# Rescheduling the hand-over from the mixer projection units to the delta-rule loop: level products inside the last unit, a delayed final z gate, and respread substitution rows

A Trainium2 kernel in raw Bass, reviewed for correctness before it was run.

## The reference

~~~python
import jax, jax.numpy as jnp
from jax import lax
import numpy as np
D_MODEL = 1024
BATCH = 1
SEQ = 128
DEPTH = 1
DEC_BATCH = 1
DEC_SEQ = 512
PAST_LEN = 128
GRID_W = 64
CONV_WIDTH = D_MODEL // 2
DN_HEADS = 4
DN_DK = (D_MODEL // 2) // DN_HEADS
DN_DV = (D_MODEL // 2) // DN_HEADS
DN_KEY = DN_HEADS * DN_DK
DN_VAL = DN_HEADS * DN_DV
CHUNK = 64
D_FF = 2816
N_MOD = 9
EPS = 1e-6
PROJ_DIM = 3 * CONV_WIDTH + 2 * DN_KEY + 2 * DN_VAL + 4 * DN_HEADS
SPLITS = [CONV_WIDTH, 2 * CONV_WIDTH, 3 * CONV_WIDTH,
          3 * CONV_WIDTH + 2 * DN_KEY + DN_VAL,
          3 * CONV_WIDTH + 2 * DN_KEY + 2 * DN_VAL]
kernel_name = "hybrid_conv_gdn_macaron_diffusion_step"
def _rmsnorm(x, g):
    xf = x.astype(jnp.float32)
    y = xf * lax.rsqrt(jnp.mean(xf * xf, axis=-1, keepdims=True) + EPS)
    return (y * g.astype(jnp.float32)).astype(x.dtype)
def _l2norm(x):
    return x * lax.rsqrt(jnp.sum(x * x, axis=-1, keepdims=True) + EPS)
def _conv3(x, w):
    zeros = jnp.zeros_like(x[:, :1])
    prev = jnp.concatenate([zeros, x[:, :-1]], axis=1)
    nxt = jnp.concatenate([x[:, 1:], zeros], axis=1)
    return prev * w[0] + x * w[1] + nxt * w[2]
def _swiglu(h, w_in, w_out):
    a, b = jnp.split(h @ w_in, 2, axis=-1)
    return (jax.nn.silu(a) * b) @ w_out
def _gated_delta(q, k, v, beta, g, s0):
    B, L, H, DK = q.shape
    n = L // CHUNK
    to_c = lambda t: t.reshape(B, n, CHUNK, H, -1).transpose(1, 0, 3, 2, 4)
    to_s = lambda t: t.reshape(B, n, CHUNK, H).transpose(1, 0, 3, 2)
    qc, kc, vc = to_c(q * (DK ** -0.5)), to_c(k), to_c(v)
    bc = to_s(beta)
    gc = jnp.cumsum(to_s(g), axis=-1)
    tril = jnp.tril(jnp.ones((CHUNK, CHUNK), bool))
    strict = jnp.tril(jnp.ones((CHUNK, CHUNK), bool), -1)
    diff = gc[..., :, None] - gc[..., None, :]
    decay = jnp.where(tril, jnp.exp(jnp.where(tril, diff, 0.0)), 0.0)
    kb = kc * bc[..., None]
    lmat = jnp.where(strict, jnp.einsum('nbhcd,nbhed->nbhce', kb, kc) * decay, 0.0)
    eye = jnp.eye(CHUNK, dtype=jnp.float32)
    tmat = lax.linalg.triangular_solve(eye + lmat, jnp.broadcast_to(eye, lmat.shape),
                                       left_side=True, lower=True, unit_diagonal=True)
    u = tmat @ (vc * bc[..., None])
    wk = tmat @ (kb * jnp.exp(gc)[..., None])
    qk = jnp.where(tril, jnp.einsum('nbhcd,nbhed->nbhce', qc, kc) * decay, 0.0)
    qg = qc * jnp.exp(gc)[..., None]
    kg = kc * jnp.exp(gc[..., -1:] - gc)[..., None]
    g_last = jnp.exp(gc[..., -1])
    def step(s, inp):
        qg_i, kg_i, u_i, w_i, qk_i, gl_i = inp
        v_new = u_i - w_i @ s
        o = qg_i @ s + qk_i @ v_new
        s = s * gl_i[..., None, None] + jnp.einsum('bhcd,bhce->bhde', kg_i, v_new)
        return s, o
    s_fin, o = lax.scan(step, s0, (qg, kg, u, wk, qk, g_last))
    o = o.transpose(1, 0, 3, 2, 4).reshape(B, L, H, -1)
    return o, s_fin
def _mixer(h, w_in, conv_w, dn_conv_w, a_log, dt_bias, dn_norm, w_out, s0_fwd, s0_bwd, on_grid):
    B, L, _ = h.shape
    f32 = jnp.float32
    proj = h @ w_in
    cb, cc, ch, qkv, z, ab = jnp.split(proj, SPLITS, axis=-1)
    u = cc * ch
    if on_grid:
        rows = L // GRID_W
        u = _conv3(u.reshape(B, rows, GRID_W, CONV_WIDTH), conv_w).reshape(B, L, CONV_WIDTH)
    else:
        u = _conv3(u, conv_w)
    y_conv = cb * u
    qkv = jax.nn.silu(_conv3(qkv, dn_conv_w))
    q, k, v = jnp.split(qkv, [DN_KEY, 2 * DN_KEY], axis=-1)
    q = _l2norm(q.astype(f32).reshape(B, L, DN_HEADS, DN_DK))
    k = _l2norm(k.astype(f32).reshape(B, L, DN_HEADS, DN_DK))
    v = v.astype(f32).reshape(B, L, DN_HEADS, DN_DV)
    ab = ab.astype(f32).reshape(B, L, 4, DN_HEADS)
    A = jnp.exp(a_log.astype(f32))
    dtb = dt_bias.astype(f32)
    g_f = -A[0] * jax.nn.softplus(ab[:, :, 0] + dtb[0])
    beta_f = jax.nn.sigmoid(ab[:, :, 1])
    g_b = -A[1] * jax.nn.softplus(ab[:, :, 2] + dtb[1])
    beta_b = jax.nn.sigmoid(ab[:, :, 3])
    o_f, s_f = _gated_delta(q, k, v, beta_f, g_f, s0_fwd.astype(f32))
    rev = lambda t: t[:, ::-1]
    o_b, s_b = _gated_delta(rev(q), rev(k), rev(v), rev(beta_b), rev(g_b), s0_bwd.astype(f32))
    o = o_f + rev(o_b)
    o = _rmsnorm(o, dn_norm) * jax.nn.silu(z.astype(f32)).reshape(B, L, DN_HEADS, DN_DV)
    y_dn = o.reshape(B, L, DN_VAL).astype(h.dtype)
    out = jnp.concatenate([y_conv, y_dn], axis=-1) @ w_out
    return out, s_f.astype(h.dtype), s_b.astype(h.dtype)
def _layer(x, mod, s0_fwd, s0_bwd, on_grid, norm_ffn1, w_ffn1_in, w_ffn1_out, norm_mix, w_mix_in, conv_w,
           dn_conv_w, dn_a_log, dn_dt_bias, dn_norm, w_mix_out, norm_ffn2, w_ffn2_in, w_ffn2_out):
    sh1, sc1, gt1, sh2, sc2, gt2, sh3, sc3, gt3 = jnp.split(mod, N_MOD, axis=-1)
    h = _rmsnorm(x, norm_ffn1) * (1 + sc1) + sh1
    x = x + 0.5 * gt1 * _swiglu(h, w_ffn1_in, w_ffn1_out)
    h = _rmsnorm(x, norm_mix) * (1 + sc2) + sh2
    m, s_f, s_b = _mixer(h, w_mix_in, conv_w, dn_conv_w, dn_a_log, dn_dt_bias, dn_norm, w_mix_out,
                         s0_fwd, s0_bwd, on_grid)
    x = x + gt2 * m
    h = _rmsnorm(x, norm_ffn2) * (1 + sc3) + sh3
    x = x + 0.5 * gt3 * _swiglu(h, w_ffn2_in, w_ffn2_out)
    return x, s_f, s_b
def setup_inputs(seed: int = 0) -> dict:
    key = jax.random.key(seed)
    ks = jax.random.split(key, 24)
    nrm = lambda k, shape, s: jax.random.normal(k, shape, jnp.float32) * s
    gain = lambda k, shape: 1.0 + 0.02 * jax.random.normal(k, shape, jnp.float32)
    dt = jnp.exp(jax.random.uniform(ks[15], (DEPTH, 2, DN_HEADS), jnp.float32,
                                    np.log(1e-3), np.log(1e-1)))
    return {
        "x_prompt": nrm(ks[0], (BATCH, SEQ, D_MODEL), 1.0),
        "x_sample": nrm(ks[1], (DEC_BATCH, DEC_SEQ, D_MODEL), 1.0),
        "state_dn_fwd": nrm(ks[2], (DEC_BATCH, DEPTH, DN_HEADS, DN_DK, DN_DV), 1.0),
        "state_dn_bwd": nrm(ks[3], (DEC_BATCH, DEPTH, DN_HEADS, DN_DK, DN_DV), 1.0),
        "c": nrm(ks[4], (DEC_BATCH, D_MODEL), 1.0),
        "c_ctx": nrm(ks[5], (D_MODEL,), 1.0),
        "w_ada": nrm(ks[6], (DEPTH, D_MODEL, N_MOD * D_MODEL), 0.5 * D_MODEL ** -0.5),
        "b_ada": nrm(ks[7], (DEPTH, N_MOD * D_MODEL), 0.02),
        "norm_ffn1": gain(ks[8], (DEPTH, D_MODEL)),
        "w_ffn1_in": nrm(ks[9], (DEPTH, D_MODEL, 2 * D_FF), D_MODEL ** -0.5),
        "w_ffn1_out": nrm(ks[10], (DEPTH, D_FF, D_MODEL), D_FF ** -0.5),
        "norm_mix": gain(ks[11], (DEPTH, D_MODEL)),
        "w_mix_in": nrm(ks[12], (DEPTH, D_MODEL, PROJ_DIM), D_MODEL ** -0.5),
        "conv_w": nrm(ks[13], (DEPTH, 3, CONV_WIDTH), 3 ** -0.5),
        "dn_conv_w": nrm(ks[14], (DEPTH, 3, 2 * DN_KEY + DN_VAL), 3 ** -0.5),
        "dn_a_log": jnp.log(jax.random.uniform(ks[16], (DEPTH, 2, DN_HEADS), jnp.float32, 1.0, 16.0)),
        "dn_dt_bias": dt + jnp.log(-jnp.expm1(-dt)),
        "dn_norm": gain(ks[17], (DEPTH, DN_DV)),
        "w_mix_out": nrm(ks[18], (DEPTH, CONV_WIDTH + DN_VAL, D_MODEL), (CONV_WIDTH + DN_VAL) ** -0.5),
        "norm_ffn2": gain(ks[19], (DEPTH, D_MODEL)),
        "w_ffn2_in": nrm(ks[20], (DEPTH, D_MODEL, 2 * D_FF), D_MODEL ** -0.5),
        "w_ffn2_out": nrm(ks[21], (DEPTH, D_FF, D_MODEL), D_FF ** -0.5),
        "norm_final": gain(ks[22], (D_MODEL,)),
    }
def reference(x_prompt, x_sample, state_dn_fwd, state_dn_bwd, c, c_ctx, w_ada, b_ada, norm_ffn1, w_ffn1_in,
              w_ffn1_out, norm_mix, w_mix_in, conv_w, dn_conv_w, dn_a_log, dn_dt_bias, dn_norm, w_mix_out,
              norm_ffn2, w_ffn2_in, w_ffn2_out, norm_final):
    xp, xs = x_prompt, x_sample
    nb = xp.shape[0]
    zero_state = jnp.zeros((nb, DN_HEADS, DN_DK, DN_DV), jnp.float32)
    new_f, new_b = [], []
    for l in range(DEPTH):
        lw = (norm_ffn1[l], w_ffn1_in[l], w_ffn1_out[l], norm_mix[l], w_mix_in[l], conv_w[l], dn_conv_w[l],
              dn_a_log[l], dn_dt_bias[l], dn_norm[l], w_mix_out[l], norm_ffn2[l], w_ffn2_in[l], w_ffn2_out[l])
        mod_ctx = (jax.nn.silu(c_ctx) @ w_ada[l] + b_ada[l])[None, None, :]
        mod_lat = (jax.nn.silu(c) @ w_ada[l] + b_ada[l])[:, None, :]
        xp, sf, sb = _layer(xp, mod_ctx, zero_state, zero_state, False, *lw)
        new_f.append(sf)
        new_b.append(sb)
        xs, _, _ = _layer(xs, mod_lat, state_dn_fwd[:, l], state_dn_bwd[:, l], True, *lw)
    y_prompt = _rmsnorm(xp, norm_final)
    y_sample = _rmsnorm(xs, norm_final)
    new_state_dn_fwd = jnp.stack(new_f, axis=1)
    new_state_dn_bwd = jnp.stack(new_b, axis=1)
    return (y_prompt, y_sample, new_state_dn_fwd, new_state_dn_bwd)
_drawn_inputs = setup_inputs
def setup_inputs(seed=0):
    import zlib
    import numpy as np
    out = dict(_drawn_inputs(seed))
    spreads = {}
    factors = {'state_dn_bwd': 2.887,
     'norm_ffn1': 8.0,
     'dn_norm': 64.0,
     'norm_ffn2': 21.738,
     'norm_final': 7.935}
    for name, (base, spread) in spreads.items():
        noise = np.random.default_rng([zlib.crc32(name.encode()), seed]).standard_normal(out[name].shape)
        drawn = base * np.exp(spread * noise) if base else spread * noise
        out[name] = __import__('jax').numpy.asarray(drawn.astype(out[name].dtype))
    for name, factor in factors.items():
        out[name] = (out[name] * factor).astype(out[name].dtype)
    return out
~~~

## The kernel before

This version passed the check below.

Parts that the change does not touch are left out, as marked.

~~~python
from contextlib import ExitStack
import numpy as np
import concourse.bass as bass
from concourse import mybir
F32 = mybir.dt.float32
F32R = mybir.dt.float32r
BF16 = mybir.dt.bfloat16
ALU = mybir.AluOpType
ACT = mybir.ActivationFunctionType
P = 128
D = 1024
KD = D // P
TP, TS = 128, 512
T = TP + TS
TH = T // 2
NC = T // P
FF = 2816
CUT = 3
TCUT = CUT * P
KF = FF // P
KO = ((0, 8), (8, 15), (15, 22))
NP = (8, 4)
S0 = (0, KF - NP[0])
SE = (S0[1], S0[1] + KF - NP[1])
HEADS = 4
CW = D // 2
# ... lines 27 to 29 left out
NAB = 4 * HEADS
BS = 16
LEV0 = 4
LEVELS = 3
BPC = P // BS
GROUPS_DN = 2 * NC
HPL = BPC * (BS * P + BS)
PREP0 = 11
CONV0, Z_0 = 12, 24
GRID_W = 64
EPS = 1e-6
NEG = -1e30
U_F1I = 0
U_F1O = U_F1I + 2 * NP[0]
U_MI = U_F1O + 3 * KD
U_MO = U_MI + 28
U_F2I = U_MO + KD
U_F2O = U_F2I + 2 * NP[1]
U_END = U_F2O + 3 * KD + 3
U_IN, U_OUT = (U_F1I, U_F2I), (U_F1O, U_F2O)
A_F1I = 0
A_F1O = A_F1I + 2 * NP[0]
A_MI = A_F1O + KD
A_MO = A_MI + 28
A_F2I = A_MO + KD
A_F2O = A_F2I + 2 * NP[1]
A_IN, A_OUT = (A_F1I, A_F2I), (A_F1O, A_F2O)
R_CTX, R_C, R_N1, R_NM, R_N2, R_NF, R_CONV, R_DNC, R_DNN = 0, 8, 16, 24, 32, 40, 48, 60, 96
NROWS = 97
C_ID, C_TRI, C_LEV, C_BLK = 0, P, 3 * P, 3 * P + LEVELS * P
C_NEG = C_BLK + P
C_SUB = C_NEG + 2 * P
C_ROW = C_SUB + BS * BS
NCONST = C_ROW + 8
# ... lines 64 to 84 left out
def hybrid_layer(nc, x_prompt, x_sample, state_f, state_b, c, c_ctx, w_ada, b_ada, norm1, w1i, w1o, norm_mix,
# ... lines 86 to 88 left out
    with ctx:
        sem = lambda name: ctx.enter_context(nc.semaphore(name))
# ... lines 91 to 128 left out
        KB = 1024
# ... lines 130 to 136 left out
        ADA = 4
# ... lines 138 to 145 left out
        B = 4 * T
# ... lines 147 to 181 left out
        DT = per("DT")
# ... lines 183 to 194 left out
        NT = [NTa, one("NTb")]
# ... lines 196 to 204 left out
        W = per("W")
        QK, qg, ke = (per(n) for n in ("QK", "qg", "ke"))
        kg, VN, VD, Sa, Sb, Sc = (per(n) for n in ("kg", "VN", "VD", "Sa", "Sb", "Sc"))
        keep = lambda name, n: nc.dram_tensor(name, [NC, 2, n], F32).ap()
        d_lt = nc.dram_tensor("d_lt", [(NC + 1) // 2, 2 * HEADS * HPL], F32).ap()
        d_qk, d_qg, d_ke = keep("d_qk", P * CW), keep("d_qg", P * CW), keep("d_ke", P * CW)
        d_sel = nc.dram_tensor("d_sel", [(NC + 1) // 2, 2 * 4 * P * HEADS * BS], F32).ap()
# ... lines 212 to 227 left out
        GB = KF * B
# ... lines 229 to 236 left out
        VB = 4 * 4 * TH
        V = [{n: twin(f"{n}_{f}", [P, 4, TH], at_g + GB + 2 * VB * i, VB) for i, n in enumerate(names)}
# ... lines 239 to 253 left out
        ps = [ctx.enter_context(nc.psum_tensor(f"ps{i}", [P, 512], F32)) for i in range(8)]
        acc = [[ps[2 * s][:, 0:TH], ps[2 * s + 1][:, 0:TH]] for s in (0, 1, 3)]
        accw = [[ps[2 * s][:, 0:TH], ps[2 * s + 1][:, 0:TH + 2]] for s in (0, 1, 3)]
        PART = (slice(0, TH), slice(TH, T))
        PARTW = (slice(0, TH), slice(TH, T + 2))
# ... lines 259 to 264 left out
        WAB_IN, TRI_IN, LEV_IN, S_IN = 16 + 16, 16 + 80, 16 + 48, 16 + 16
# ... lines 266 to 318 left out
        GROUPS = ((0, 0, TP), (1, TP, T))
# ... lines 320 to 327 left out
        PIECES = ((0, 0, TP, 0, 0), (0, TP, TH, 1, TP), (1, 0, TH, 1, TH))
# ... lines 329 to 338 left out
        PREPARED = (0, 1, 4, 2, 3)
# ... lines 340 to 346 left out
        ODONE, EARLY = (0, 3, 2, 4, 1), 3
# ... lines 348 to 359 left out
        def _(sp):
# ... lines 361 to 490 left out
            for n in range(28):
                col = strip_col(n)
                load_w(U_MI + n, n % 2, w_mi_v[:, :, col:col + P], KD)
                if n == 1:
# ... lines 495 to 500 left out
                    sp.dma_start(sub["mask"][:, :, :], consts[:, C_SUB:C_SUB + BS * BS].rearrange(
                        "p (a b) -> p a b", a=BS)).then_inc(in_tri, 16)
                    sp.dma_start(gsm["adt"][:, 0:8], a_log.rearrange("a b h -> a (b h)").to_broadcast([P, 8])
                                 ).then_inc(in_tri, 16)
# ... lines 505 to 580 left out
        def _(pe):
            def unit(u, slot, kt, hi, lo, a_slot, start=True, stop=True, k0=0, h_wait=None, wide=True,
# ... lines 583 to 596 left out
                last.then_inc(mm_done, 1)
            def acc_wait(a_half, slot):
                if not (isinstance(a_half, int) and a_half == 0):
                    pe.wait_ge(acc_free[slot], a_half)
            def sum_squares(m):
                pe.wait_ge(ssq_rdy, KD * m)
# ... lines 603 to 705 left out
            def swiglu_in(i, u0, a0, after=(lambda: None, lambda: None)):
                for b in range(2):
                    acc_wait(a0 // 2 + i, b)
                    unit(u0 + 2 * i + b, b, KD, h_hi, h_lo, b)
                    after[b]()
# ... lines 711 to 733 left out
            def seven(f, s, q):
                X, Y, Z, W = xyzw[q]
# ... lines 736 to 738 left out
                if early:
                    acc_wait(A_OUT[f] // 2 - 2 + (1 if first else 2), 0)
                    pe.wait_ge(*tl_rdy(f, 4 if first else 6))
                else:
# ... lines 743 to 747 left out
                if early:
                    acc_wait(A_OUT[f] // 2 - 2 + (1 if first else 2), 1)
                else:
                    pe.wait_ge(*c21_rdy(s - 2))
# ... lines 752 to 782 left out
            def swiglu_out(u0, a0, g0, g_hi, g_lo, before=lambda j: None, after=lambda j: None, upto=KD):
                for j in range(upto):
                    s = j % 2
                    before(j)
                    acc_wait(a0 // 2 + j // 2, s)
                    for b, (k0, k1) in enumerate(KO):
                        unit(u0 + 3 * j + b, (3 * j + b) % 2, k1 - k0, g_hi, g_lo, s, start=b == 0, stop=b == 2, k0=k0,
# ... lines 790 to 853 left out
            x_bank, u_bank, t_bank = ps[3], ps[7], ps[0]
            def level_x(n, m):
                pe.wait_ge(*nt_rdy(n, m))
                if m == 0:
# ... lines 858 to 873 left out
                    pe.wait_ge(rc_rdy, 2 * n + m)
                for h in range(HEADS):
                    last = pe.matmul(hs(u_bank, h), Xm[:, h, :], (rc_of(n, m - 1) if m else Rc0)[:, h, :], start=True, stop=True)
                last.then_inc(tr_mm, 1)
            def turn_r(n, m):
                pe.wait_ge(re_rdy, 2 * n + m + 1)
                if n > 0 or m > 0:
                    pe.wait_ge(t_rdy, 2 * n + m)
                for h in range(HEADS):
                    last = pe.transpose(hs(t_bank, h), re_of(n, m)[:, h, :], ident[:, :])
                last.then_inc(tt_mm, 1)
            def first_levels(k):
                if k == 2:
                    level_tr(0, 0)
                if k == 5:
                    acc_wait(A_MO // 2, 0)
                    turn_r(0, 0)
            acc_wait(A_MI // 2, 0)
            unit(U_MI, 0, KD, h_hi, h_lo, 0, h_wait=lambda k: (h_rdy, KD + k + 1))
            sum_squares(1)
            acc_wait(A_MI // 2, 1)
            unit(U_MI + 1, 1, KD, h_hi, h_lo, 1)
            spread(1)
            for n in range(2, 28):
                if n == 2:
                    unit(U_MI + n, 0, KD, h_hi, h_lo, 2)
                else:
                    acc_wait(A_MI // 2 + n // 2, n % 2)
                    unit(U_MI + n, n % 2, KD, h_hi, h_lo, n % 2,
                         between=(lambda k: gate_sums() if k == 1 else None) if n == PREP0 else
# ... lines 904 to 934 left out
                    if g == 0:
                        products(0)
                if 0 <= g + 1 < GROUPS_DN:
                    row(*divmod(g + 1, 2))
                if n == 25:
                    tokens(0)
                if n == 26:
                    tokens(1)
                    for d in range(2):
                        pe.wait_ge(lt_rdy[d], NC)
                        pe.wait_ge(qk_rdy[d], NC)
                    level_x(0, 0)
            level_x(0, 1)
            def w_product(n, d, s_in):
                pe.wait_ge(in_ke[d], 16 * n)
                pe.wait_ge(s_rdy[d], n)
                if n == 1:
                    pe.wait_ge(in_s[d], S_IN)
                for h in range(HEADS):
                    last = pe.matmul(hs(bank[d][1], h), ke[d][:, h, :], s_in[:, h, :], start=True, stop=True)
                last.then_inc(w_mm[d], 1)
            def v_product(n, d):
                pe.wait_ge(wa_rdy, 2 * n + d + 1)
                pe.wait_ge(wc_rdy, 2 * n + d + 1)
                if n > 0:
# ... lines 960 to 1007 left out
            for n in range(-1, NC):
# ... lines 1009 to 1011 left out
                    pe.wait_ge(tok_evB, NC)
                if n >= 0:
                    for d in range(2):
                        v_product(n, d)
                if n == NC - 1:
                    o_squares(0)
                    for d in range(2):
                        for half in range(2):
                            o_product(n, d, half)
                    o_squares(1)
                if n < 0:
                    tokens(2)
                    acc_wait(A_MO // 2, 1)
                elif more:
                    level_tr(nx, 0)
                    s_product(n, 0)
                    turn_r(nx, 0)
                    s_product(n, 1)
                    level_x(nx, 1)
                    o_product(n, 0, 0)
                if more:
                    level_tr(nx, 1)
                    if n >= 0:
                        o_product(n, 0, 1)
                        w_product(nx, 0, s_of(nx, 0))
                    else:
                        tokens(3)
                    turn_r(nx, 1)
                    if n >= 0:
                        w_product(nx, 1, s_of(nx, 1))
                    else:
                        tokens(4)
                    level_x(nx, 2)
                    if n >= 0:
                        o_product(n, 1, 0)
                    level_tr(nx, 2)
                    if n >= 0:
                        o_product(n, 1, 1)
                    if nx < NC - 1:
                        level_x(nx + 1, 0)
            def pair_tile(k, wait=None, units=(0, 1)):
                if wait is not None:
                    pe.wait_ge(yl_rdy, wait)
                hi, lo = (yc_hi, yc_lo) if k < 4 else (yo_hi, yo_lo)
                for s in units:
# ... lines 1057 to 1091 left out
            for j in range(2, KD):
                if j > 2:
                    acc_wait(A_MO // 2 + j // 2, j % 2)
                mix_out(j)
            acc_wait(A_F2I // 2, 0)
            unit(U_F2I, 0, KD, h_hi, h_lo, 0, h_wait=lambda k: (h_rdy, 2 * KD + k + 1))
            sum_squares(2)
            acc_wait(A_F2I // 2, 1)
            unit(U_F2I + 1, 1, KD, h_hi, h_lo, 1, between=lambda k: spread(2) if k == 3 else None)
            unit(U_F2I + 2, 0, KD, h_hi, h_lo, 2)
            acc_wait(A_F2I // 2 + 1, 1)
            unit(U_F2I + 3, 1, KD, h_hi, h_lo, 1)
            for i in range(2, NP[1]):
# ... lines 1105 to 1129 left out
            swiglu_out(U_F2O, A_F2O, KF, g2_hi, g2_lo, banks_free(1), lambda j: turned(j - 1) if j > 0 else None, upto=KD - 1)
            acc_wait(A_F2O // 2 + 3, 1)
            for b, (k0, k1) in enumerate(KO):
                part(U_F2O + 3 * (KD - 1) + b, (KD - 1 + b) % 2, ps[2], 0, TCUT, k0, k1, b == 0, b == 2)
            turned(KD - 2)
            acc_wait(A_F2O // 2 + 4, 0)
            for b, (k0, k1) in enumerate(KO):
                part(U_F2O + 3 * KD + b, b % 2, ps[0], TCUT, T, k0, k1, b == 0, b == 2)
# ... lines 1138 to 1146 left out
        def _(act):
# ... lines 1148 to 1160 left out
            act.dma_start(vrow[R_DNC:R_DNC + 36, :],
                         dn_conv_w[0].rearrange("w (k p) -> (w k) p", p=P)).then_inc(in_vec, 16)
            act.dma_start(vrow[R_DNN:R_DNN + 1, :], dn_norm).then_inc(in_vec, 16)
            act.dma_start(brow[:, :], b_ada[0].rearrange("(k p) -> k p", p=P)).then_inc(in_vec, 16)
            for t in range(NC):
# ... lines 1166 to 1168 left out
            act.wait_ge(vec_tr, 1)
            nc.scalar.activation(vec[:, :], ps[0][:, 0:NROWS], ACT.Copy).then_inc(vec_rdy, 1)
            nc.scalar.activation(bada[:, :], ps[0][:, P:P + 9 * KD], ACT.Copy).then_inc(vec_rdy, 1)
            act.wait_ge(misc_set, 5)
            act.wait_ge(sq_rdy, NC)
            nc.scalar.activation(rms[:, :], rms[:, :], ACT.Sqrt, bias=eps[:, :], scale=1.0 / D).then_inc(rt_rdy, 1)
            act.wait_ge(vec_rdy, 2)
            nc.scalar.activation(ccol[:, :, 0:2], vec[:, 0:16].rearrange("p (i k) -> p k i", i=2), ACT.Silu
# ... lines 1177 to 1183 left out
            def ada_out(n, width, dst=ada_r):
                act.wait_ge(ada_mm, (2, 4, 8, 16, 24, 25, 26, 27)[n])
                if n > 0:
                    act.wait_ge(ada_tr, n)
                nc.scalar.activation(dst[:, 0:width], adap[:, 0:width], ACT.Copy).then_inc(ada_row, 1)
            def root(m):
                act.wait_ge(sum_mm, 2 * m)
                nc.scalar.activation(rms[:, :], ps[5][:, 2 * P:2 * P + NC], ACT.Sqrt, bias=eps[:, :], scale=1.0 / D
                                     ).then_inc(rt_rdy, 1)
            def spread_out(m):
                act.wait_ge(sum_mm, 2 * m + 1)
                nc.scalar.activation(rinv[:, 0:4 * P], ps[4][:, :], ACT.Copy)
                nc.scalar.activation(rinv[:, 4 * P:T], ps[5][:, 0:P], ACT.Copy).then_inc(r_rdy, 1)
            def gained_hi(m, k):
                act.wait_ge(gain_rdy, 1 + k // 4 if m == 0 else 3 + m)
# ... lines 1199 to 1212 left out
            def gate_in(i, a0, i0):
                act.wait_ge(acc_free[0], a0 // 2 + i + 1)
                for g, t0, t1 in GROUPS:
                    last = nc.scalar.activation(sa[:, t0:t1], sa[:, t0:t1], ACT.Silu, bias=sa[:, T + g:T + g + 1])
# ... lines 1217 to 1232 left out
            def part_hi(f, i, v, src):
                if i < 4:
                    act.wait_ge(*tsum(f, i))
                nc.scalar.activation(v[0][:, :, :], src, ACT.Copy).then_inc(vhi, 1)
            def next_hi(f, i):
                split_hi(U_IN[f] + i, i % 2, KD, (U_IN[f] + i) // 2)
# ... lines 1239 to 1249 left out
            def operand_hi(s, p, w, src):
                nc.scalar.activation(w[0][:, :], src, ACT.Copy).then_inc(oh_rdy, 1)
            def hi_a11(f, s, q, free):
                act.wait_ge(*free)
# ... lines 1254 to 1267 left out
            def seven(f, s, q, prep=True, before_c11=lambda: None):
                X, Y, Z, W = xyzw[q]
                first = isinstance(s, int) and s == S0[f]
                if not first:
                    act.wait_ge(*c12_rdy(s - 1))
                    nc.scalar.activation(c12, c12, ACT.Silu).then_inc(act_ev, 1)
                act.wait_ge(pr_done, 7 * s + 1)
                if not first:
                    act.wait_ge(*u2_rdy(s - 1))
                nc.scalar.activation(p1, X, ACT.Copy).then_inc(act_ev, 1)
                hi_last(f, s, q, ((mm_done, U_OUT[f]),) * 2 if first else ((pr_done, 7 * s - 1), (pr_done, 7 * s)))
                if first:
                    part_hi(f, 5, B21, hf[:, 4:KD, 0:TH])
                    part_hi(f, 6, B22, hf[:, 4:KD, TH:T])
                    for i in range(2):
                        act.wait_ge(*tl_rdy(f, 4))
                        nc.scalar.activation(B11[i][:, :, :], b11_g[i][:, :, :].bitcast(F32), ACT.Copy).then_inc(vhi, 1)
                if prep:
                    hi_a11(f, s + 1, 1 - q, (pr_done, 7 * s + 1))
                before_c11()
                act.wait_ge(pr_done, 7 * s + 5)
                act.wait_ge(*g_before(f, s))
                nc.scalar.activation(c11, X, ACT.Silu).then_inc(act_ev, 1)
                if prep:
                    hi_four(f, s + 1, 1 - q, (pr_done, 7 * s + 5))
            def halve_hi(f, k):
# ... lines 1294 to 1297 left out
                act.wait_ge(*g_made(f, k))
                nc.scalar.activation(g2_hi[:, k, :], g32[:, k, :], ACT.Copy).then_inc(gh_rdy, 1)
            def strassen(f):
                tail(f)
# ... lines 1302 to 1319 left out
                act.wait_ge(*c12_rdy(SE[f] - 1))
                nc.scalar.activation(c12, c12, ACT.Silu).then_inc(act_ev, 1)
                for k in range(9, 17):
                    halve_hi(f, k)
# ... lines 1324 to 1360 left out
            def split_mix(n):
                u = U_MI + n + 2
                if n < 26:
                    split_hi(u, n % 2, KD, u // 2)
            def tok(t):
                act.wait_ge(tok_tr, 2 * t + 1)
                if t == 0:
                    act.wait_ge(st_lt, 16 * NC)
                    for d in range(2):
                        act.wait_ge(st_qk[d], 16 * (3 * NC - 2))
                nc.scalar.activation(ktok[:, t, :], ps[4 if t < 2 else 1][:, :], ACT.Copy).then_inc(tok_evA, 1)
            def x_out(n, m):
                act.wait_ge(x_mm, 3 * n + m + 1)
                if n > 0 or m > 0:
                    act.wait_ge(tr_mm, 3 * n + m)
                nc.scalar.activation(flat(Xm), ps[6 if n == 0 and m < 2 else 3][:, :], ACT.Copy).then_inc(xm_rdy, 1)
            def t_out(n, m):
                act.wait_ge(tt_mm, 2 * n + m + 1)
                nc.scalar.activation(flat(Tm), ps[0][:, :], ACT.Copy).then_inc(t_rdy, 1)
            def rows_on(n):
                act.wait_ge(re_rdy, 2 * n + 1)
                if n > 0:
                    act.wait_ge(wa_rdy, 2 * n)
                    act.wait_ge(tr_mm, 3 * n)
                for i, dst in ((2, re_of(n, 1)), (3, rc_of(n, 1))):
                    nc.scalar.activation(flat(dst), flat(Re[0]), ACT.Identity, scale=rows[:, i:i + 1]).then_inc(eq_rdy, 1)
            def biased(dst, func):
                for g, t0, t1 in GROUPS:
                    last = nc.scalar.activation(dst[:, t0:t1], pn[:, t0:t1], func, bias=pn[:, T + g:T + g + 1])
                return last
            for n in range(28):
                evicted = (acc_free[n % 2], A_MI // 2 + n // 2 + 1)
                if n == 4:
                    act.wait_ge(in_wab, WAB_IN)
                    nc.scalar.activation(wab_2[:, :, 0, :], wab[:, :, :], ACT.Copy).then_inc(wab_h, 1)
                if n == 9:
                    act.wait_ge(ab_ev, 4)
                    nc.scalar.activation(gsm["t1"][:, :, :, :], gsm["t1"][:, :, :, :], ACT.Exp).then_inc(act_g, 1)
                    nc.scalar.activation(gsm["beta"][:, :, :, :], gsm["t3"][:, :, :, :], ACT.Exp).then_inc(act_g, 1)
                    act.wait_ge(in_tri, TRI_IN)
                    nc.scalar.activation(gsm["adt"][:, 0:8], gsm["adt"][:, 0:8], ACT.Exp).then_inc(act_g, 1)
                    act.wait_ge(act_g, 3)
                    nc.scalar.activation(gsm["t1"][:, :, :, :], gsm["t1"][:, :, :, :], ACT.Ln, bias=1.0
# ... lines 1404 to 1447 left out
                if n < CONV0:
                    act.wait_ge(*evicted)
                    if n > 0:
                        act.wait_ge(uc_rdy, n)
                        act.wait_ge(qs_rdy, n)
                    biased(cc, ACT.Identity).then_inc(pb_rdy, 1)
                    act.wait_ge(pb_rdy, n + 1)
                    tile = qkv_tile(n)
                    tap = vec[:, R_DNC + 12 + tile:R_DNC + 13 + tile]
                    nc.scalar.activation(cv[:, :], cc[:, :], ACT.Identity, scale=tap).then_inc(cv_rdy, 1)
                    act.wait_ge(uc_rdy, n + 1)
                    nc.scalar.activation(qkv[:, tile, :], cv[:, :], ACT.Silu).then_inc(qs_rdy, 1)
                    if n < 4:
                        act.wait_ge(qs_rdy, n + 1)
                        nc.scalar.activation(ss[:, n, :], qkv[:, tile, :], ACT.Square).then_inc(q2_rdy, 1)
                elif n >= Z_0:
                    k = n - Z_0
                    act.wait_ge(*evicted)
                    biased(zs[:, k, :], ACT.Silu).then_inc(z_rdy, 1)
                    act.wait_ge(z_rdy, 2 * k + 1)
                    nc.scalar.activation(zs[:, k, :], zs[:, k, :], ACT.Copy, scale=vec[:, R_DNN:R_DNN + 1]
                                         ).then_inc(z_rdy, 1)
                elif n % 3 == 0:
                    act.wait_ge(*evicted)
                    if n == CONV0:
                        act.wait_ge(uc_rdy, 12)
                    else:
                        act.wait_ge(u_rdy, (n - CONV0) // 3)
                    biased(cc, ACT.Identity).then_inc(cc_rdy, 1)
            def w_out(n):
                act.wait_ge(rc_rdy, 2 * n + 2)
                for d in range(2):
                    p0 = 64 * (1 - d)
                    if n > 0:
                        act.wait_ge(v_mm[d], n)
                    nc.scalar.activation(flat(W[d])[p0:p0 + 64], flat(rc_of(n, 1))[p0:p0 + 64], ACT.Copy).then_inc(wc_rdy, 1)
            def o_out(n, d):
                act.wait_ge(o_mm[1 if n == 0 else d], n + 1)
                nc.scalar.activation(ot[:, :, chunk(n, d) * P:chunk(n, d) * P + P], ps[4 * d + 2][:, :].rearrange(
                    "p (h j) -> p h j", h=HEADS), ACT.Copy).then_inc(o_read[d], 1)
            def first_state(d):
                act.wait_ge(s_mm[d], 1)
                nc.scalar.activation(flat(Sb[d]), ps[4 * d + 1][:, :], ACT.Copy).then_inc(s_rdy[d], 1)
            def o_square(i):
                c0 = ODONE[i]
# ... lines 1493 to 1496 left out
            for n in range(-1, NC):
# ... lines 1498 to 1521 left out
                        o_out(0, 0)
                    if n == 3:
                        split_hi(U_MO + 1, 1, KD, U_MO // 2)
                    if nx < NC - 1:
                        x_out(nx + 1, 0)
                    if n == 3:
                        act.wait_ge(st_sel, 3 * SEL_ST)
                        o_square(0)
                if n in (1, 2):
                    act.wait_ge(y_rdy, 4)
                    for k in (2 * n - 2, 2 * n - 1):
                        nc.scalar.activation(yc_hi[:, k, :], yc[:, k, :], ACT.Copy).then_inc(yh_rdy, 1)
                if n == 0:
                    for h in range(HEADS):
                        nc.scalar.activation(qkv[:, h, :], qkv[:, h, :], ACT.Square, scale=P * EPS ** 0.5
                                             ).then_inc(oq_rdy, 1)
                    for d, out in enumerate((s_out_f, s_out_b)):
                        act.wait_ge(s_rdy[d], 1)
                        act.dma_start(out[0, 0].rearrange("h k v -> k h v"), Sb[d][:, :, :]).then_inc(out_done, 16)
            for i, (d, seen) in enumerate(((0, NC - 1), (1, NC - 2), (0, NC), (1, NC - 1))):
                act.wait_ge(o_read[d], seen)
                o_square(i + 1)
            for d in range(2):
                act.wait_ge(o_mm[d], NC)
            act.wait_ge(w_in[0], 16 * ((U_MO + 2) // 2) + 16)
            nc.scalar.activation(w3_hi[:, :], w_raw[:, 0, :], ACT.Copy).then_inc(hi_ready, 1)
            act.wait_ge(osum, NC)
            nc.scalar.activation(rc[:, :], ps[7][:, 0:HEADS * NC], ACT.Sqrt, bias=eps_o[:, :], scale=1.0 / P
# ... lines 1550 to 1581 left out
            def scale_x(j, t0=0, t1=T):
                if j > 1:
                    act.wait_ge(y_tr, j - 1)
                nc.scalar.activation(xg[:, j % 2, t0:t1], x[:, j, t0:t1], ACT.Identity,
                                     scale=vec[:, R_NF + j:R_NF + j + 1]).then_inc(xg_rdy, 1)
            def copy_y(j):
                act.wait_ge(y_tr, j + 1)
                nc.scalar.activation(yo[:, 0:4, j * P:j * P + P], ps[6][:, :].rearrange("p (t f) -> p t f", t=4), ACT.Copy)
                nc.scalar.activation(yo[:, 4, j * P:j * P + P], ps[7][:, 0:P], ACT.Copy).then_inc(y_ev, 1)
            def copy_last(i, t0, t1, bank):
                act.wait_ge(y_tr, KD + i)
                nc.scalar.activation(yo[:, t0:t1, P * (KD - 1):], bank[:, 0:(t1 - t0) * P].rearrange(
                    "p (t f) -> p t f", t=t1 - t0), ACT.Copy).then_inc(y_ev, 1)
            def root_last(i, t0, t1, bank):
                act.wait_ge(sum_mm, 6 + i)
                nc.scalar.activation(rfin[:, t0:t1], bank[:, t0:t1], ACT.Sqrt, bias=eps[:, :], scale=1.0 / D
                                     ).then_inc(rt_rdy, 1)
            def scale_row(i, t):
                act.wait_ge(r_rdy, 7 + i)
                act.wait_ge(y_ev, KD + 2 * i)
                nc.scalar.activation(yo[:, t, :], yo[:, t, :], ACT.Copy, scale=rfin[:, t:t + 1]).then_inc(y_ev, 1)
            def after_ffn2(j):
                square(3 * KD + j, j, (x_upd, 2 * KD + j + 1))
# ... lines 1605 to 1609 left out
            L = 3 * (KD - 1)
# ... lines 1611 to 1627 left out
        def _(dve):
# ... lines 1629 to 1683 left out
            def scaled(dst, a_slot, slot):
                for b in range(2):
                    last = nc.vector.tensor_tensor(dst[:, PARTW[b]], accw[a_slot][b], rinv[:, PARTW[b]], ALU.mult)
                last.then_inc(acc_free[slot], 1)
            def first_gains(n):
                ada_cols(n, KD + 4 * n, 1)
# ... lines 1690 to 1719 left out
            def gate_first(f, i):
                dve.wait_ge(acc_free[1], A_IN[f] // 2 + i + 1)
                dve.wait_ge(sa_rdy, i + (SA0[f] + 1))
                dst = g32[:, i, :] if isinstance(i, int) else g32[:, bass.ds(i, 1), :].rearrange("p a t -> p (a t)")
# ... lines 1724 to 1765 left out
            def seven(f, s, q, prep=True, before_c21=lambda: None):
                X, Y, Z, W = xyzw[q]
# ... lines 1768 to 1967 left out
            G = gsm
# ... lines 1969 to 1984 left out
            def gates_second():
                dve.wait_ge(act_g, 4)
                link(nc.vector.tensor_tensor(G["t2"][:, :, :, :], G["t2"][:, :, :, :], G["t1"][:, :, :, :], ALU.add))
                for d in range(2):
                    A = G["adt"][:, 4 * d:4 * d + 4].rearrange("p (a h) -> p a h", a=1).to_broadcast([P, NC, HEADS])
# ... lines 1990 to 2006 left out
            def prepare(i, d):
# ... lines 2008 to 2021 left out
                if d == 1 and i % 2 == 0:
# ... lines 2023 to 2026 left out
                    else:
                        for e in range(2):
                            nc.vector.tensor_tensor(flat(LTp[e]), flat(LTp[e]), flat(LTp[3 - e]), ALU.add).then_inc(ls_rdy, 1)
            def sub_start(b):
                dve.wait_ge(pk_in, 64 * (b + 1))
                if b == 0:
# ... lines 2033 to 2039 left out
                link(nc.vector.tensor_scalar(xs[:, :, :], mask[:, :, :], 0.0, None, ALU.max))
            def sub_rows(j1, j0, b=0):
                neg, xs, tmp = sub["n"], x_of[b], sub["tmp"]
                for j in range(j1, j0 - 1, -1):
# ... lines 2044 to 2048 left out
            def sub_end(b=0):
                if b > 0:
                    dve.wait_ge(st_sel, b * SEL_ST)
                nc.vector.tensor_copy(sub["xt"][:, :, :], x_of[b][:, :, :].rearrange("p a b -> p b a")
                                      ).then_inc(solved, 1)
            def tok(t):
                dve.wait_ge(tok_tr, 2 * t + 2)
                if t == 0:
# ... lines 2057 to 2076 left out
            for n in range(28):
# ... lines 2078 to 2094 left out
                        last = nc.vector.tensor_tensor(abt[:, PARTW[b]], ps[4 + b][0:2 * NAB, 0:TH + 2 * b],
                                                       rinv[0:2 * NAB, PARTW[b]], ALU.mult)
                    link(last)
                    for g, t0, t1 in GROUPS:
                        last = nc.vector.tensor_scalar(abt[:, t0:t1], abt[:, t0:t1], abt[:, T + g:T + g + 1], None, ALU.add)
                    last.then_inc(ab_ev, 1)
                if 9 <= n <= PREP0:
                    for t in range(2 * (n - 9), min(2 * (n - 9) + 2, NC)):
                        kt = qkv[:, 4:8, t * P:t * P + P]
                        dve.wait_ge(k_mm, t + 1)
                        nc.vector.tensor_tensor(kt, kt, ps[4 + t % 2][:, :].rearrange("p (h j) -> p h j", h=HEADS), ALU.mult
                                                ).then_inc(qn_rdy, 1)
                if n == 26:
                    tok(0)
                if n == 27:
                    dve.wait_ge(in_lev, LEV_IN)
                    update(0, 0)
                    tok(1)
                    sub_rows(1, 0, 1)
                    sub_end(1)
                    rows_add(0)
                    sub_start(2)
                    sub_rows(BS - 2, 11, 2)
                dve.wait_ge(mm_done, U_MI + n + 1)
                if n == 0:
                    dve.wait_ge(r_rdy, 4)
                elif n <= 12:
                    dve.wait_ge(pb_rdy, n)
                elif n > Z_0:
                    dve.wait_ge(z_rdy, 2 * (n - Z_0 - 1) + 1)
                elif n % 3 == 0:
                    dve.wait_ge(y_rdy, (n - CONV0) // 3)
                elif n % 3 == 1:
                    dve.wait_ge(cc_rdy, (n - CONV0) // 3 + 1)
                scaled(pn, 2 if n == 2 else n % 2, n % 2)
# ... lines 2130 to 2137 left out
                elif n % 3 == 1:
                    m = (n - CONV0) // 3
                    dve.wait_ge(acc_free[n % 2], A_MI // 2 + n // 2 + 1)
                    shifted(uu, cc).then_inc(u_rdy, 1)
                    dve.wait_ge(u_rdy, m + 1)
# ... lines 2143 to 2153 left out
                elif n % 3 == 2:
                    m = (n - CONV0) // 3
                    dve.wait_ge(acc_free[n % 2], A_MI // 2 + n // 2 + 1)
                    shifted(yc[:, m, :], cv).then_inc(y_rdy, 1)
                if n == 7:
# ... lines 2159 to 2162 left out
                if n == 20:
                    sub_start(0)
                    sub_rows(BS - 2, 9)
                if n == 21:
                    sub_rows(8, 3)
                if n == 23:
                    sub_rows(2, 0)
                    sub_end()
                if n == 24:
                    sub_start(1)
                    sub_rows(BS - 2, 9, 1)
                if n == 25:
                    sub_rows(8, 4, 1)
                if n == 26:
                    sub_rows(3, 2, 1)
                if n == 27:
                    sub_rows(10, 8, 2)
            bank = [[ps[4 * d + i] for i in range(4)] for d in range(2)]
            b3 = lambda t: t[:, :].rearrange("p (h j) -> p h j", h=HEADS)
            s_of = lambda n, d: {0: None, 1: Sc[d], 2: Sa[d], 3: Sc[d], 4: Sa[d]}[n]
            def o_add(i):
                c0 = ODONE[i]
                dve.wait_ge(osq_rdy, i + 1)
                if i == 0:
                    dve.wait_ge(oq_rdy, HEADS)
                nc.vector.tensor_tensor(osq[i % 3][:, :, :], osq[i % 3][:, :, :], qkv[:, 0:4, c0 * P:c0 * P + P], ALU.add
                                        ).then_inc(oq_rdy, 1)
            def w_add(n):
                dve.wait_ge(tr_mm, 3 * n + 3)
# ... lines 2192 to 2226 left out
            for n in range(-1, NC):
# ... lines 2228 to 2232 left out
                    o_add(1)
                    split_lo(U_MO + 1, 1, KD)
                if more:
                    if n >= 0:
                        update(nx, 0)
                    if n > 0:
                        for d in range(2):
                            new_state(n, d)
                    if n >= 0:
                        rows_add(nx)
                    if n < 0:
                        tok(2)
                        sub_rows(7, 7, 2)
                    update(nx, 1)
                    if n == 3:
                        split_lo(U_MO, 0, KD)
                    if n < 0:
                        tok(3)
                        sub_rows(6, 6, 2)
                    else:
                        for d in range(2):
                            v_less(nx, d)
                        if n < 2:
                            sub_rows((4, 1)[n], (3, 1)[n], 2)
                if n > 0 and not o_first(n, 0):
                    o_out(n, 0)
                if n == NC - 1:
                    o_add(2)
                if more:
                    if n < 0:
                        tok(4)
                    w_add(nx)
                    if n < 0:
                        sub_rows(5, 5, 2)
                    if n == 3:
                        o_add(0)
                if n > 0 and not o_first(n, 1):
                    o_out(n, 1)
                if n == 0:
                    sub_rows(2, 2, 2)
                if n == 1:
                    sub_rows(0, 0, 2)
                    sub_end(2)
            def o_low(i):
                c0 = ODONE[i]
                dve.wait_ge(yh_rdy, 4 + i + 1)
                nc.vector.tensor_tensor(yo_lo[:, :, c0 * P:c0 * P + P], ot[:, :, c0 * P:c0 * P + P],
                                        yo_hi[:, :, c0 * P:c0 * P + P].bitcast(F32), ALU.subtract).then_inc(yl_rdy, 1)
            def o_scale(i):
                c0 = ODONE[i]
                oc = ot[:, :, c0 * P:c0 * P + P]
                if i < EARLY:
                    dve.wait_ge(oz_rdy, i + 1)
                dve.wait_ge(ob_mm, i + 1)
                nc.vector.tensor_tensor(oc, oc, b3(ps[4 + i % 3]), ALU.mult).then_inc(on_rdy, 1)
            dve.wait_ge(z_rdy, 8)
            for i in range(EARLY, NC):
                o_add(i)
# ... lines 2291 to 2344 left out
            L = 3 * (KD - 1)
# ... lines 2346 to 2375 left out
        def _(pool):
            G = gsm
# ... lines 2378 to 2448 left out
            for i in range(EARLY):
                oc = ot[:, :, ODONE[i] * P:ODONE[i] * P + P]
                pool.wait_ge(osq_rdy, i + 1)
                nc.gpsimd.tensor_tensor(oc, oc, zs[:, :, ODONE[i] * P:ODONE[i] * P + P], ALU.mult).then_inc(oz_rdy, 1)
_INS = ["x_prompt", "x_sample", "state_dn_fwd", "state_dn_bwd", "c", "c_ctx", "w_ada", "b_ada", "norm_ffn1",
        "w_ffn1_in", "w_ffn1_out", "norm_mix", "w_mix_in", "conv_w", "dn_conv_w", "dn_a_log", "dn_dt_bias", "dn_norm",
        "w_mix_out", "norm_ffn2", "w_ffn2_in", "w_ffn2_out", "norm_final"]
_OUTS = [(1, TP, D), (1, TS, D), (1, 1, HEADS, P, P), (1, 1, HEADS, P, P)]
def kernel(**inputs):
# ... lines 2458 to 2461 left out
    for name in _INS:
        a = np.ascontiguousarray(inputs[name])
        arrays[f"in_{name}"] = a
        args.append(nc.dram_tensor(f"in_{name}", a.shape, mybir.dt.from_np(a.dtype), kind="ExternalInput").ap())
    arrays["in_consts"] = constants()
    args.append(nc.dram_tensor("in_consts", (P, NCONST), F32, kind="ExternalInput").ap())
    for i, shape in enumerate(_OUTS):
        args.append(nc.dram_tensor(f"out_{i}", shape, F32, kind="ExternalOutput").ap())
# ... lines 2470 to 2473 left out
~~~

## The change

The change shortens the seam between the 28 mixer projection units and the chunk loop. The Tensor engine now runs the first chunk's level transform, its turn and the second level's X product inside unit 27, and it waits for accumulator slot 1 only before the first product that needs that bank. The Scalar engine postpones the last z gate to iteration 1 of the chunk loop, so that it can serve the level chain instead of waiting for unit 27 to be evicted. The Vector engine takes the first token chunk one unit earlier and moves the third substitution batch's rows later into the chunk loop.

~~~diff
--- before.py
+++ after.py
@@ -882,13 +882,15 @@
                 for h in range(HEADS):
                     last = pe.transpose(hs(t_bank, h), re_of(n, m)[:, h, :], ident[:, :])
                 last.then_inc(tt_mm, 1)
             def first_levels(k):
-                if k == 2:
+                if k == 1:
                     level_tr(0, 0)
-                if k == 5:
+                if k == 4:
                     acc_wait(A_MO // 2, 0)
                     turn_r(0, 0)
+                if k == 6:
+                    level_x(0, 1)
             acc_wait(A_MI // 2, 0)
             unit(U_MI, 0, KD, h_hi, h_lo, 0, h_wait=lambda k: (h_rdy, KD + k + 1))
             sum_squares(1)
             acc_wait(A_MI // 2, 1)
@@ -943,9 +945,8 @@
                     for d in range(2):
                         pe.wait_ge(lt_rdy[d], NC)
                         pe.wait_ge(qk_rdy[d], NC)
                     level_x(0, 0)
-            level_x(0, 1)
             def w_product(n, d, s_in):
                 pe.wait_ge(in_ke[d], 16 * n)
                 pe.wait_ge(s_rdy[d], n)
                 if n == 1:
@@ -1020,9 +1021,8 @@
                             o_product(n, d, half)
                     o_squares(1)
                 if n < 0:
                     tokens(2)
-                    acc_wait(A_MO // 2, 1)
                 elif more:
                     level_tr(nx, 0)
                     s_product(n, 0)
                     turn_r(nx, 0)
@@ -1040,8 +1040,9 @@
                     if n >= 0:
                         w_product(nx, 1, s_of(nx, 1))
                     else:
                         tokens(4)
+                        acc_wait(A_MO // 2, 1)
                     level_x(nx, 2)
                     if n >= 0:
                         o_product(n, 1, 0)
                     level_tr(nx, 2)
@@ -1387,8 +1388,15 @@
             def biased(dst, func):
                 for g, t0, t1 in GROUPS:
                     last = nc.scalar.activation(dst[:, t0:t1], pn[:, t0:t1], func, bias=pn[:, T + g:T + g + 1])
                 return last
+            def z_gate(n):
+                k = n - Z_0
+                act.wait_ge(acc_free[n % 2], A_MI // 2 + n // 2 + 1)
+                biased(zs[:, k, :], ACT.Silu).then_inc(z_rdy, 1)
+                act.wait_ge(z_rdy, 2 * k + 1)
+                nc.scalar.activation(zs[:, k, :], zs[:, k, :], ACT.Copy, scale=vec[:, R_DNN:R_DNN + 1]
+                                     ).then_inc(z_rdy, 1)
             for n in range(28):
                 evicted = (acc_free[n % 2], A_MI // 2 + n // 2 + 1)
                 if n == 4:
                     act.wait_ge(in_wab, WAB_IN)
@@ -1459,15 +1467,10 @@
                     nc.scalar.activation(qkv[:, tile, :], cv[:, :], ACT.Silu).then_inc(qs_rdy, 1)
                     if n < 4:
                         act.wait_ge(qs_rdy, n + 1)
                         nc.scalar.activation(ss[:, n, :], qkv[:, tile, :], ACT.Square).then_inc(q2_rdy, 1)
-                elif n >= Z_0:
-                    k = n - Z_0
-                    act.wait_ge(*evicted)
-                    biased(zs[:, k, :], ACT.Silu).then_inc(z_rdy, 1)
-                    act.wait_ge(z_rdy, 2 * k + 1)
-                    nc.scalar.activation(zs[:, k, :], zs[:, k, :], ACT.Copy, scale=vec[:, R_DNN:R_DNN + 1]
-                                         ).then_inc(z_rdy, 1)
+                elif Z_0 <= n < 27:
+                    z_gate(n)
                 elif n % 3 == 0:
                     act.wait_ge(*evicted)
                     if n == CONV0:
                         act.wait_ge(uc_rdy, 12)
@@ -1530,8 +1533,10 @@
                 if n in (1, 2):
                     act.wait_ge(y_rdy, 4)
                     for k in (2 * n - 2, 2 * n - 1):
                         nc.scalar.activation(yc_hi[:, k, :], yc[:, k, :], ACT.Copy).then_inc(yh_rdy, 1)
+                if n == 1:
+                    z_gate(27)
                 if n == 0:
                     for h in range(HEADS):
                         nc.scalar.activation(qkv[:, h, :], qkv[:, h, :], ACT.Square, scale=P * EPS ** 0.5
                                              ).then_inc(oq_rdy, 1)
@@ -2103,19 +2108,16 @@
                         kt = qkv[:, 4:8, t * P:t * P + P]
                         dve.wait_ge(k_mm, t + 1)
                         nc.vector.tensor_tensor(kt, kt, ps[4 + t % 2][:, :].rearrange("p (h j) -> p h j", h=HEADS), ALU.mult
                                                 ).then_inc(qn_rdy, 1)
-                if n == 26:
-                    tok(0)
                 if n == 27:
                     dve.wait_ge(in_lev, LEV_IN)
                     update(0, 0)
                     tok(1)
-                    sub_rows(1, 0, 1)
+                    sub_rows(0, 0, 1)
                     sub_end(1)
+                    sub_start(2)
                     rows_add(0)
-                    sub_start(2)
-                    sub_rows(BS - 2, 11, 2)
                 dve.wait_ge(mm_done, U_MI + n + 1)
                 if n == 0:
                     dve.wait_ge(r_rdy, 4)
                 elif n <= 12:
@@ -2171,13 +2173,12 @@
                 if n == 24:
                     sub_start(1)
                     sub_rows(BS - 2, 9, 1)
                 if n == 25:
+                    tok(0)
                     sub_rows(8, 4, 1)
                 if n == 26:
-                    sub_rows(3, 2, 1)
-                if n == 27:
-                    sub_rows(10, 8, 2)
+                    sub_rows(3, 1, 1)
             bank = [[ps[4 * d + i] for i in range(4)] for d in range(2)]
             b3 = lambda t: t[:, :].rearrange("p (h j) -> p h j", h=HEADS)
             s_of = lambda n, d: {0: None, 1: Sc[d], 2: Sa[d], 3: Sc[d], 4: Sa[d]}[n]
             def o_add(i):
@@ -2241,20 +2242,19 @@
                     if n >= 0:
                         rows_add(nx)
                     if n < 0:
                         tok(2)
-                        sub_rows(7, 7, 2)
                     update(nx, 1)
                     if n == 3:
                         split_lo(U_MO, 0, KD)
                     if n < 0:
                         tok(3)
-                        sub_rows(6, 6, 2)
+                        sub_rows(BS - 2, 11, 2)
                     else:
                         for d in range(2):
                             v_less(nx, d)
                         if n < 2:
-                            sub_rows((4, 1)[n], (3, 1)[n], 2)
+                            sub_rows((7, 2)[n], (5, 2)[n], 2)
                 if n > 0 and not o_first(n, 0):
                     o_out(n, 0)
                 if n == NC - 1:
                     o_add(2)
@@ -2262,17 +2262,17 @@
                     if n < 0:
                         tok(4)
                     w_add(nx)
                     if n < 0:
-                        sub_rows(5, 5, 2)
+                        sub_rows(10, 8, 2)
                     if n == 3:
                         o_add(0)
                 if n > 0 and not o_first(n, 1):
                     o_out(n, 1)
                 if n == 0:
-                    sub_rows(2, 2, 2)
+                    sub_rows(4, 3, 2)
                 if n == 1:
-                    sub_rows(0, 0, 2)
+                    sub_rows(1, 0, 2)
                     sub_end(2)
             def o_low(i):
                 c0 = ODONE[i]
                 dve.wait_ge(yh_rdy, 4 + i + 1)
~~~

## The check

The check is the build for the chip, then a run in the instruction-level simulator with its race detector on. The run must end, and the outputs must be finite and agree with the reference within bounds. The ways it can end:

A. it passes
B. a data race: two accesses to the same memory (SBUF, PSUM or DRAM) that nothing orders, a PSUM bank conflict among them
C. a semaphore race: a wait that different increments can meet, or an increment or clear that is not ordered with a wait and can change what the wait sees
D. deadlock or hang: instructions wait on each other for ever, whether the build finds the cycle, the simulator stops, or the run times out
E. NaN or inf turns up in an output or on the way
F. wrong values: finite, but they differ from the reference by more than the check allows
G. a read of memory that was never written or still holds another tile's data, or an access out of bounds
H. the build refuses the kernel: no space, an operand or instruction that the hardware rules do not allow, or a check of the builder such as low-precision accumulation
I. the chip stops the program with an error

## The review, before the run

**Scalar engine, projection loop (least trusted).** The old chain was `if n < CONV0`, `elif n >= Z_0`, `elif n % 3 == 0`. The middle test is now `elif Z_0 <= n < 27: z_gate(n)`.

With CONV0 = 12 and Z_0 = 24, trips 24, 25 and 26 take the gate. Trip 27 is meant to do nothing here, because `z_gate(27)` was moved. But 27 fails the new test, falls to the next `elif`, and 27 % 3 == 0. So trip 27 enters the convolution branch:

- It runs `act.wait_ge(*evicted)`, which is `acc_free[1] >= A_MI//2 + 14`. This is the wait the move was meant to take off this engine.
- Since n != CONV0, it then runs `act.wait_ge(u_rdy, (n - CONV0) // 3)`, which is `u_rdy >= 5`.
- After that would come `biased(cc, ACT.Identity).then_inc(cc_rdy, 1)`.

The Vector engine raises `u_rdy` in `shifted(uu, cc).then_inc(u_rdy, 1)`, once per m, and follows it with `dve.wait_ge(u_rdy, m + 1)`. That wait agrees with a count of one per m. The convolution trips are n = 13, 16, 19, 22, so m = 0..3 and the final value is 4. Trip 25 cannot be a fifth, because `yc` and the taps cover four tiles (CW / P = 4). The genuine Scalar waits at n = 15, 18, 21 ask for 1, 2, 3. Nothing supplies 5.

The Scalar engine therefore stops at trip 27 and never reaches the chunk loop. The token copies for t >= 2, the later `x_out`/`t_out` and every `w_out` are missing. The Tensor engine then waits for evictions that never come, and the Vector engine waits in `tok` or `update`.

If `t_out(0, 0)` lies after this point in the Scalar stream, the stall is earlier still. `level_x(0, 1)` at k == 6 would hold unit 27, so `acc_free[1]` would not reach its count. Either way the run cannot end.

**Other places checked**

- Substitution rows: batch 1 takes 14..9, 8..4, 3..1, 0. Batch 2 takes 14..11, 10..8, 7..5, 4..3, 2, 1..0. Each row runs once, in descending order, before its `sub_end`.
- `tok(0)` at the end of Vector trip 25: PE `tokens(0)` follows unit 25, whose operands do not depend on later Vector work as far as is shown. Safe on the visible code.
- `level_x(0, 1)` inside unit 27: `x_out` reads `ps[6 if n == 0 and m < 2 else 3]`, so this product is in bank 6, while unit 27 accumulates in banks 2 and 3. No bank conflict.
- `turn_r(0, 0)` at k == 4 writes bank 0 behind `acc_wait(A_MO // 2, 0)`, so unit 26 is already evicted.
- `acc_wait(A_MO // 2, 1)` now stands just before `level_x(0, 2)`, the first visible use of bank 3. The Scalar half of `tokens(2..4)` uses bank 1. The Vector half's bank is not shown, but `tokens(2)` already ran before this wait.
- `z_rdy`: Vector trip 27 needs 5, which `z_gate(26)` gives. `dve.wait_ge(z_rdy, 8)` comes after the chunk loop, so a gate at n == 1 would meet it.
- `pn` must stay intact until that late gate. The buffer layout is not shown, so an alias written in iterations -1..1 would be a second problem, but execution never gets that far.
- Shapes, dtypes and numerics of the moved operations are unchanged.

Only an unseen `continue` for n == 27, or a fifth increment of `u_rdy`, would save it. Neither fits the visible code.

A 2%, B 2%, C 0.5%, D 94%, E 0.3%, F 0.7%, G 0.3%, H 0.1%, I 0.1%.

Forecast: D.

## The result

The version deadlocked.

~~~text
DeadlockException: Deadlock detected!
simulate(): machine quiescent with 24 timeline(s) still parked — deadlock:
  core 0 I-11640: parked on SemWait { wait: SyncWait { sync_type: semaphore, id: 177, ant_name: Some("tok_tr"), wait_mode: sem_ge_imm, wait_value: Some(10), wait_reg: None }, receive_overhead_ns: 7 }
  core 0 I-11642: parked on DeviceAcquire { device: Engine { engine: DVE, component: WAIT_STAGE }, role: OTHER, parts: DeviceParts { mask: 65535, mode: 0 } }
  core 0 I-12679: parked on SemWait { wait: SyncWait { sync_type: semaphore, id: 178, ant_name: Some("tok_evA"), wait_mode: sem_ge_imm, wait_value: Some(5), wait_reg: None }, receive_overhead_ns: 8 }
  core 0 I-5369: parked on DeviceAcquire { device: Engine { engine: PE, component: WAIT_STAGE }, role: OTHER, parts: DeviceParts { mask: 65535, mode: 0 } }
  core 0 I-5369: parked on SemWait { wait: SyncWait { sync_type: semaphore, id: 178, ant_name: Some("tok_evA"), wait_mode: sem_ge_imm, wait_value: Some(4), wait_reg: None }, receive_overhead_ns: 29 }
  core 0 I-5370: parked on DeviceAcquire { device: Engine { engine: PE, component: WAIT_STAGE }, role: OTHER, parts: DeviceParts { mask: 65535, mode: 0 } }
  core 0 I-5371: parked on DeviceAcquire { device: Engine { engine: PE, component: WAIT_STAGE }, role: OTHER, parts: DeviceParts { mask: 65535, mode: 0 } }
  core 0 I-5372: parked on DeviceAcquire { device: Engine { engine: PE, component: WAIT_STAGE }, role: OTHER, parts: DeviceParts { mask: 65535, mode: 0 } }
  core 0 I-5374: parked on DeviceAcquire { device: Engine { engine: PE, component: WAIT_STAGE }, role: OTHER, parts: DeviceParts { mask: 65535, mode: 0 } }
  core 0 I-5375: parked on DeviceAcquire { device: Engine { engine: PE, component: WAIT_STAGE }, role: OTHER, parts: DeviceParts { mask: 65535, mode: 0 } }
  core 0 I-5376: parked on DeviceAcquire { device: Engine { engine: PE, component: WAIT_STAGE }, role: OTHER, parts: DeviceParts { mask: 65535, mode: 0 } }
  core 0 I-5377: parked on DeviceAcquire { device: Engine { engine: PE, component: WAIT_STAGE }, role: OTHER, parts: DeviceParts { mask: 65535, mode: 0 } }
  core 0 I-648: parked on SemWait { wait: SyncWait { sync_type: semaphore, id: 177, ant_name: Some("tok_tr"), wait_mode: sem_ge_imm, wait_value: Some(10), wait_reg: None }, receive_overhead_ns: 0 }
  core 0 I-9358: parked on SemWait { wait: SyncWait { sync_type: semaphore, id: 169, ant_name: Some("u_rdy"), wait_mode: sem_ge_imm, wait_value: Some(5), wait_reg: None }, receive_overhead_ns: 8 }
[cut]
~~~

## The repair

A later version passed the same check. Against the failing version:

~~~diff
--- before.py
+++ after.py
@@ -1462,20 +1462,21 @@
                     act.wait_ge(pb_rdy, n + 1)
                     tile = qkv_tile(n)
                     tap = vec[:, R_DNC + 12 + tile:R_DNC + 13 + tile]
                     nc.scalar.activation(cv[:, :], cc[:, :], ACT.Identity, scale=tap).then_inc(cv_rdy, 1)
                     act.wait_ge(uc_rdy, n + 1)
                     nc.scalar.activation(qkv[:, tile, :], cv[:, :], ACT.Silu).then_inc(qs_rdy, 1)
                     if n < 4:
                         act.wait_ge(qs_rdy, n + 1)
                         nc.scalar.activation(ss[:, n, :], qkv[:, tile, :], ACT.Square).then_inc(q2_rdy, 1)
-                elif Z_0 <= n < 27:
-                    z_gate(n)
+                elif n >= Z_0:
+                    if n < 27:
+                        z_gate(n)
                 elif n % 3 == 0:
                     act.wait_ge(*evicted)
                     if n == CONV0:
                         act.wait_ge(uc_rdy, 12)
                     else:
                         act.wait_ge(u_rdy, (n - CONV0) // 3)
                     biased(cc, ACT.Identity).then_inc(cc_rdy, 1)
             def w_out(n):
                 act.wait_ge(rc_rdy, 2 * n + 2)
~~~

## Why

**The fault.** The Scalar engine's projection loop chose its work for each trip with `if n < CONV0`, `elif n >= Z_0`, `elif n % 3 == 0`. The change moved the last z gate to iteration 1 of the chunk loop (`if n == 1:` / `z_gate(27)`). It narrowed the middle test to `elif Z_0 <= n < 27:`.

That test did two jobs. It started the gate, and it kept trips 24 to 27 out of the convolution branch below it. With the narrower test, trip 27 fails `n < CONV0` (12) and `Z_0 <= n < 27`. It then meets `elif n % 3 == 0`, and 27 % 3 is 0. It runs `act.wait_ge(u_rdy, (n - CONV0) // 3)`, and (27 - 12) // 3 = 5.

Of the Scalar trips that reach this wait, it is the only one that asks for 5. Trips 15, 18 and 21 ask for 1, 2 and 3, trip 12 takes the `uc_rdy` wait, and trip 24 takes the gate.

The shown producer is the Vector line `shifted(uu, cc).then_inc(u_rdy, 1)` in the `n % 3 == 1` branch. Trips 13, 16, 19 and 22 give four increments. The parked wait on `u_rdy` with `wait_value: Some(5)` shows that no fifth arrived.

**How the others stop.** Scalar trip 27 comes before the Scalar chunk loop in code order. `act.wait_ge(*evicted)` comes first in the wrong branch, so it had been met when the `u_rdy` wait parked.

On the Vector engine, `dve.wait_ge(tok_tr, 2 * t + 2)` equals 10 at t = 4. The `tok(4)` call stands in iteration n = -1, after the whole projection loop. So Vector had passed every `u_rdy` increment, and the wait for 5 could never be met.

On the Tensor engine, `tokens(4)` follows `tokens(3)` and `turn_r(nx, 1)` in iteration n = -1. Its parked wait is `tok_evA` at 4. Scalar raises `tok_evA` once per `tok(t)`, so the fourth increment, from `tok(3)`, is missing. The Scalar engine works in order and is parked on `u_rdy`, so that copy stands behind this wait.

The order is therefore as follows. Scalar waits for an increment that does not exist, Tensor waits for Scalar's `tok(3)`, and Vector waits for Tensor's `tokens(4)`. This is a wait that cannot be satisfied, with others queued behind it, and not a cycle.

**The repair.** It restores `elif n >= Z_0:` and puts `if n < 27:` around `z_gate(n)` inside it. Trip 27 enters the branch, does nothing, and never reaches the `u_rdy` wait. This is a cure: the unintended wait is gone, and so are the unintended write of `cc` and increment of `cc_rdy` behind it.

The repair changes nothing else. The late `z_gate(27)`, `level_x(0, 1)` inside unit 27, the moved `acc_wait(A_MO // 2, 1)`, the earlier `tok(0)` and the new row split all remain in the version that passed. They are not the cause.

**Not settled.** The body of `tokens` and the place of Scalar's `tok` calls are not printed. That the wait for 4 guards the reuse of bank 1 by `tokens(4)` is an inference from `ps[4 if t < 2 else 1]`. Of the parked semaphore waits, the listing names an engine only for I-5369 (PE). I-9358 and I-11640 are placed on Scalar and Vector by their wait values and the code. I-648 and I-12679 are not placed, and the listing is cut.

## On a chip

Yes, a chip would hang as well: the Scalar wait asks for a fifth increment of `u_rdy` that the program never issues, so the run would end in a timeout. This rests on the code and on the Trainium skill's page "Debugging Trainium Hangs", which lists unsatisfiable semaphore waits as a cause of hangs; it was not run on a chip.

## The review in hindsight

The review was right in both cause and letter. The step that decided it was to run the real trip number through the whole branch chain: "But 27 fails the new test, falls to the next `elif`, and 27 % 3 == 0." It then set the wait value 5 against the four increments at n = 13, 16, 19 and 22. It closed the escape through trip 25 with the four tiles of `yc`. The tool's `u_rdy` wait for 5 is exactly the predicted one.

Two details were looser. "The token copies for t >= 2" are missing was stated although no Scalar `tok` call is printed. The Tensor engine stopped on `tok_evA` at 4, which points to `tok(3)` as the first copy missing. `tokens(3)` reuses bank 1, so the copy for chunk 2 had very probably been made; that is an inference.

The conditional "the stall is earlier still" did not happen. Vector was already at `tok(4)` in the chunk loop, so unit 27 had finished and been evicted. Neither point touches the verdict.

## What to carry to other kernels

When a bound in an `elif` chain is narrowed, take the values it no longer accepts and run them through every later branch: they fall into the next test, not out of the chain. To move one trip's work elsewhere, keep the outer test and guard the body inside it. For each wait whose value is computed from a loop index, list the values over all trips that can reach it and compare the largest with the total number of increments.
